# A change to a kernel

A Trainium2 kernel in raw Bass. Each change is traced through the code before it is run; then its result is given, and at the end why.

## The inputs

From the reference program:

~~~python
D_MODEL = 2048
BATCH = 1
SEQ = 256
DEPTH = 1
HEAD_DIM = 128
N_HEADS_DSA = 8
N_HEADS_MOBA = 8
KV_LATENT = 256
IDX_HEADS = 16
IDX_DIM = 64
DSA_TOPK_MAX = 256
MOBA_BLOCK = 256
MOBA_TOPK_MAX = 3
N_MEM = 256
N_HEADS_MEM = 4
D_FF = -(-8 * D_MODEL // (3 * 256)) * 256
ATTN_Q_BLOCK = 128
MOBA_Q_BLOCK = 64
DSA_WIDTH = N_HEADS_DSA * HEAD_DIM
MOBA_WIDTH = N_HEADS_MOBA * HEAD_DIM
MEM_WIDTH = N_HEADS_MEM * HEAD_DIM
SPLIT_SIZES = (DSA_WIDTH, KV_LATENT, IDX_HEADS * IDX_DIM, IDX_DIM, IDX_HEADS,
               MOBA_WIDTH, MOBA_WIDTH, MOBA_WIDTH, D_MODEL, D_MODEL)
IN_WIDTH = sum(SPLIT_SIZES)
ALPHA = (2.0 * DEPTH) ** 0.25
BETA = (8.0 * DEPTH) ** -0.25
LN_EPS = 1e-5
D_MIX = D_MODEL
D_FOURIER = D_MIX // 2
N_FOURIER_GROUPS = 4
FOURIER_GROUP = D_FOURIER // N_FOURIER_GROUPS
D_MLSTM = D_MIX - D_FOURIER
N_MLSTM_HEADS = 4
HEAD_V = D_MLSTM // N_MLSTM_HEADS
HEAD_QK = HEAD_V // 2
D_QK = N_MLSTM_HEADS * HEAD_QK
N_GATES = 4 * N_MLSTM_HEADS
CHUNK = 64
def setup_inputs(seed=0):
    out = dict(first_inputs(seed))
    for name, value in second_inputs(seed + 1).items():
        if name != "x":
            out[name + "_2"] = value
    return out
def setup_inputs(seed=0):
    import zlib
    import numpy as np
    out = dict(_drawn_inputs(seed))
    spreads = {}
    factors = {'b_gate': 8.0,
     'kv_norm_g': 8.0,
     'idx_k_norm_g': 8.0,
     'idx_k_norm_b': 8.0,
     'norm1_w_2': 8.0,
     'mlstm_norm_w_2': 28.144,
     'norm2_w_2': 8.0,
     'b_conv_2': 8.0,
     'norm_f_w_2': 7.681}
    for name, (base, spread) in spreads.items():
        noise = np.random.default_rng([zlib.crc32(name.encode()), seed]).standard_normal(out[name].shape)
        drawn = base * np.exp(spread * noise) if base else spread * noise
        out[name] = __import__('jax').numpy.asarray(drawn.astype(out[name].dtype))
    for name, factor in factors.items():
        out[name] = (out[name] * factor).astype(out[name].dtype)
    return out
~~~

## The kernel

This version passes the check below. Parts that the changes do not touch are left out, as marked.

~~~python
from contextlib import ExitStack
import numpy as np
import concourse.bass as bass
from concourse import mybir
F32 = mybir.dt.float32
F32R = mybir.dt.float32r
BF16 = mybir.dt.bfloat16
I32 = mybir.dt.int32
ALU = mybir.AluOpType
ACT = mybir.ActivationFunctionType
AX_X = mybir.AxisListType.X
P = 128
S = 256
T = S // P
D = 2048
# ... lines 16 to 25 left out
FC = FF // 512
LH = 4
DV = 256
# ... lines 29 to 39 left out
def block_of(x, n, kt):
    first = S * kt + skew(n, kt)
    return x[:, first:first + S]
def blocks_of(x, n, b):
    first, step = 2 * b * S + skew(n, 2 * b), S + skew(n, 2 * b + 1) - skew(n, 2 * b)
# ... lines 45 to 62 left out
CH, _ = starts(CHUNKS)
SRC, _ = starts(WIDE)
COL, NCOL = starts(COLS)
TURNS_DONE = [(SRC[name] + size) // 4 for name, size in WIDE]
ADA_OUT, ADA_UP, ADA_DOWN = 2, 6, 2
assert 4 * ADA_OUT + FC * ADA_UP + (FT // 4) * ADA_DOWN == ADA
BLOCKS = [(0, 0, 0, 256, 0), (0, 1, 128, 256, 256), (1, 0, 0, 128, 384), (1, 1, 0, 256, 512)]
class Order:
    def __init__(self, eng, sem):
        self.eng, self.sem, self.n, self.i, self.per = eng, sem, 0, None, 0
    def mark(self, ins):
        ins.then_inc(self.sem, 1)
        self.n += 1
# ... lines 76 to 82 left out
def at(first, i=None, per=0):
    return first if i is None else i * per + first
def two_blocks(nc, x, xt, memt, stream, w_ada, cols, rows, ln_g, ln_b, norm_f, c_row, gate_bias, dft, out):
    with ExitStack() as ctx:
        def sem(name):
            return ctx.enter_context(nc.semaphore(name))
        place = [16512]
        def sb(name, shape, dt=F32, offset=None):
            here = place[0] if offset is None else offset
            if offset is None:
                size = int(np.prod(shape[1:])) * (2 if dt == BF16 else 4)
                place[0] += -(-size // 32) * 32
            return nc.alloc_sbuf_tensor_at(name, shape, dt, offset=here)
# ... lines 96 to 109 left out
        at_pool = place[0] + SHIFT + (at_shi - place[0]) % 1024
        at_pool2 = at_pool + 49152
# ... lines 112 to 170 left out
        dlo = [sb("dlo1", [P, 4, S], F32R, at_pool2 + 4096 - SHIFT), sb("dlo2", [P, 4, S], F32R, at_pool2 + 28672 + 1024 - SHIFT)]
        silu = sb("silu", [P, 1024], F32, at_pool2 - SHIFT)
        conv = sb("conv", [P, 2, 1024], F32, at_pool2 + 4096)
        diags = [sb("diag1", [P, KT, P], F32, at_pool2), sb("diag2", [P, KT, P], F32, at_pool2 + 12288)]
        gates_in_rows = [gate_row, sb("gate_row2", [P, D], F32, at_pool2 + 20480)]
        xn = sb("xn", [P, T, D], F32, at_pool)
        modulated = sb("modulated", [P, 2, 512], F32, at_pool + 16384)
        so = sb("so", [P, 8, S], F32, at_pool + 16384)
        lq = sb("lq", [P, LH, S], F32, at_pool + 24576)
        lk = sb("lk", [P, LH, S], F32, at_pool + 28672)
# ... lines 181 to 187 stand in the diff
        lcols = sb("lcols", [P, 2, 16], F32, at_pool2 + 31808)
        gbias = sb("gbias", [P, 1], F32, at_pool2 + 31936)
        lx = sb("lx", [P, 768], F32, at_pool)
        le = sb("le", [P, 768], F32, at_pool + 3072)
        lp = sb("lp", [P, 768], F32, at_pool + 6144)
        lh = sb("lh", [P, T, DV], F32, at_pool + 9216)
        fy = sb("fy", [P, 2, 2 * S], F32, at_pool)
        l_squares = sb("l_squares", [P, DV], F32, at_pool + 13312)
# ... lines 196 to 203 left out
        ps = ctx.enter_context(nc.psum_tensor("ps", [P, 8, 512], F32))
# ... lines 205 to 208 left out
        def misc(n, w=1):
            return small[:, 80 + n:80 + n + w]
# ... lines 211 to 214 left out
        weights_used = sem("weights_used")
        pair_read = [sem(f"pair_read{p}") for p in range(2)]
# ... lines 217 to 222 left out
        late_landed = sem("late_landed")
# ... lines 224 to 288 left out
        l_num = sem("l_num")
        l_h = sem("l_h")
        l_sq = sem("l_sq")
        l_hn = sem("l_hn")
# ... lines 293 to 299 stand in the diff
        diag_ready = sem("diag_ready")
        gate_T = sem("gate_T")
        gate_ready = sem("gate_ready")
        out_ready = sem("out_ready")
        out_landed = sem("out_landed")
        act_order = sem("act_order")
        dve_order = sem("dve_order")
        def through(g, half=2):
            return 2 * g + half
        def pair(c):
# ... lines 310 to 315 stand in the diff
            sp.dma_start(xT[:, 0:4], xt[:, 0:4]).then_inc(xT_landed[0], 16)
            sp.dma_start(raw[0][:, D // 2:D], stream[0, :, D // 2:D]).then_inc(raw_landed[0], 16)
            for s in range(1, 4):
                sp.dma_start(xT[:, 4 * s:4 * s + 4], xt[:, 4 * s:4 * s + 4]).then_inc(xT_landed[s], 16)
# ... lines 320 to 333 left out
        def _(pool):
# ... lines 335 to 362 left out
            first = 4 * ADA_OUT
            ada_turns(2, first // 2, 2)
            power(2, 1)
            power(3, 1)
            power(4, 1)
# ... lines 368 to 374 stand in the diff
            pool.memset(lv[:, :, :, DV:DV + 2], 1.0).then_inc(built, 1)
            pool.wait_ge(built, 14)
            for d, st, t0, t1, c0 in BLOCKS:
                sign = 1 if d == 0 else -1
                pool.affine_select(out=tri[:, c0:c0 + t1 - t0], in_=tri[:, c0:c0 + t1 - t0], compare_op=ALU.is_ge,
                                   fill=0.0, base=sign * (t0 - P * st), pattern=[[sign, t1 - t0]],
# ... lines 381 to 383 left out
            def gate_diagonals(n, first):
                gate = mod[:, first:first + KT].rearrange("p (k o) -> p k o", o=1).to_broadcast([P, KT, P])
# ... lines 386 to 397 left out
        def _(act):
            order = Order(act, act_order)
            act.dma_start(raw[0][:, 0:D // 2], stream[0, :, 0:D // 2]).then_inc(first_half_landed, 16)
# ... lines 401 to 404 left out
            def upper(g, i=None, per=0):
                if g >= G:
                    return
                for half in range(2):
# ... lines 409 to 413 left out
                    if h >= 4:
                        act.wait_ge(weights_used, at(h - 3, i, 2 * per))
                    act.activation(whi[:, h % 4], raw[g % 4][:, 1024 * half:1024 * half + 1024], ACT.Copy)\
                       .then_inc(hi_ready, 1)
            def x_first_upper(b):
                if b % 2 == 0:
                    act.wait_ge(xT_landed[b // 2], 16)
                act.activation(blocks_of(xhi, 1, b), xT[:, 2 * b:2 * b + 2], ACT.Copy).then_inc(xhi_ready, 1)
# ... lines 422 to 442 left out
            def read_out(c, g, dst, func=ACT.Copy, half=2, i=None, per=0):
                act.wait_ge(weights_used, at(through(g, half), i, 2 * per))
                if i is not None:
                    params_in_place()
                act.activation(dst, pair(c), func).then_inc(pair_read[c % 2], 1)
            def read_out_rows(c, g, dst, func=ACT.Copy, half=2):
                act.wait_ge(weights_used, through(g, half))
                act.activation(dst, ps[:, 2 * (c % 2):2 * (c % 2) + 2, :], func).then_inc(pair_read[c % 2], 1)
# ... lines 451 to 463 left out
            act.wait_ge(pair_read[CH["latent"] % 2], reads(CH["latent"]))
            for t in range(T):
                act.activation(idx_r[:, t, 0:LATENT], ckv[:, t], ACT.Square, accum_out=misc(t)).then_inc(ck_squared, 1)
# ... lines 467 to 470 left out
            act.activation(ckhi[:].rearrange("p c t -> p (c t)"), ps[:, 4], ACT.Copy).then_inc(ckhi_ready, 1)
            act.wait_ge(small_T, 2)
            act.activation(kiT[:], ps[:, 5, 0:S], ACT.Copy).then_inc(ki_ready, 1)
# ... lines 474 to 508 left out
            with act.Fori(0, 2) as i:
                for q in range(4):
                    g = g0 + 2 * q
                    for j in range(2):
                        act.activation(qs[:, j], qk[:, at(8 * j + q, i, 4)], ACT.Copy).then_inc(qv_ready, 1)
# ... lines 514 to 516 left out
                    for j in range(2):
                        for t, (k0, k1) in enumerate(((0, 128), (128, 384))):
                            act.wait_ge(att_max, at(4 * q + 2 * j + t + 1, i, 16))
                            act.activation(att_e[:, j, k0:k1], att_s[:, j, k0:k1], ACT.Exp, bias=misc(8 + 2 * j + t),
                                           accum_out=misc(12 + 2 * j + t)).then_inc(att_exp, 1)
                    upper(g + 2, i, 8)
                    for j in range(2):
                        act.wait_ge(att_T, at(2 * q + j + 1, i, 8))
                        act.activation(att_pT[:, j], ps[:, 6 + j, 0:384], ACT.Copy).then_inc(att_pT_ready, 1)
# ... lines 526 to 538 left out
            with act.Fori(0, 2) as i:
                for unit in range(2):
                    g, c = g0 + 8 * unit, c0 + 3 * unit
                    gate(0, lambda m: gate_a[:, at(4 * unit + m, i, 8)], c - 3, i).then_inc(sig_ready, 1)
                    for s in range(8):
                        upper(g + s + 1, i, 16)
                        if s == 5:
                            act.wait_ge(weights_used, at(through(g + s), i, 32))
                            gate(1, lambda m: pair(c + 1)[:, S * m:S * m + S], c - 1, i).then_inc(pair_read[(c + 1) % 2], 1)
            def wide_start(name, n_ln=None):
                act.wait_ge(weights_used, through(AT[name] - 1))
# ... lines 550 to 552 left out
            def first_turn(src, hi=shi):
                for s in range(4):
                    act.activation(hi[:, s], src[:, s], ACT.Copy).then_inc(shi_ready, 1)
            def later_turns(name, src, n0, turns, hi=shi):
                g0 = AT[name] + 4 * n0
                def turn(i):
                    for s in range(4):
                        act.activation(hi[:, s], src[:, at(4 * n0 + s, i, 4)], ACT.Copy).then_inc(shi_ready, 1)
# ... lines 561 to 566 left out
            def squares(src, counts, centred, rows=(0, 1), dst=None):
                for t in rows:
                    act.wait_ge(mean_ready if centred else res_ready, counts[t])
                    bias = misc(2 + t) if centred else 0.0
                    act.activation(ps[:, 4 * t:4 * t + 4].rearrange("p b n -> p (b n)") if dst is None else dst[:], src[:, t],
                                   ACT.Square, bias=bias, accum_out=misc(4 + t)).then_inc(sq_ready, 1)
# ... lines 573 to 577 left out
            act.wait_ge(weights_used, through(AT["out1"] - 1))
            def mem_request(part):
                act.dma_start(mem_part[:], memt[:, 8 * part:8 * part + 8]).then_inc(mem_landed, 16)
            def mem_upper(part):
                act.wait_ge(mem_landed, 16 * part + 16)
                for q in range(2):
                    k = 8 * part + 4 * q
                    act.activation(mhi[:, k:k + 4], mem_part[:, 4 * q:4 * q + 4], ACT.Copy).then_inc(mhi_ready, 1)
# ... lines 586 to 613 left out
            for h in range(HEADS_MEM):
                act.wait_ge(m_max, h + 1)
                for t in range(T):
                    act.activation(mem_p[:, h, S * t:S * t + S], ps[:, 4 + h, S * t:S * t + S], ACT.Exp, bias=misc(8 + 2 * h + t),
                                   scale=HD ** -0.5, accum_out=misc(24 + 2 * h + t)).then_inc(m_exp, 1)
# ... lines 619 to 621 left out
            for h in range(HEADS_MEM):
                act.wait_ge(m_T, h + 1)
                act.activation(mem_pT[:, h], ps[:, spare + h % 2], ACT.Copy).then_inc(m_pT, 1)
# ... lines 625 to 628 left out
            for h in range(HEADS_MEM):
                act.wait_ge(m_o, h + 1)
                act.activation(shi[:, h], ps[:, 4 + h, 0:S], ACT.Copy).then_inc(shi_ready, 1)
# ... lines 632 to 636 left out
            with act.Fori(0, FC) as i:
                for s in range(8):
                    upper(g0 + s + 1, i, 8)
                    if s == 3:
                        act.wait_ge(weights_used, at(through(g0 + s), i, 16))
                        act.wait_ge(pair_read[(c0 + 1) % 2], at(reads(c0 - 1), i, 1))
                        act.activation(silu[:], pair(c0), ACT.Silu).then_inc(pair_read[c0 % 2], 1)
# ... lines 644 to 649 left out
            act.wait_ge(pair_read[(c0 + 1) % 2], reads(c0 + 2 * FC - 1))
# ... lines 651 to 669 left out
            for n in range(8):
                upper(g0 + n + 1)
                if n % 4 == 3:
                    c = CH["lstm_v"] + n // 4
                    act.wait_ge(weights_used, through(g0 + n))
# ... lines 675 to 679 left out
                    ins.then_inc(pair_read[c % 2], 1)
            act.wait_ge(g_stab, 1)
            act.activation(g_m[:], g_m[:], ACT.Exp, scale=-1.0).then_inc(g_floor, 1)
            def l_squared(h):
                for t in range(T):
# ... lines 685 to 687 left out
                    act.activation(l_squares[:], lh[:, t], ACT.Square, accum_out=misc(16 + t)).then_inc(l_sq, 1)
            for n in range(4):
                name = "lstm_o" if n < 2 else "fourier"
# ... lines 691 to 695 left out
                upper(g0 + 3)
                upper(g0 + 4)
                act.wait_ge(l_x, n + 1)
                act.activation(le[:], lx[:], ACT.Exp, scale=-1.0).then_inc(l_e, 1)
# ... lines 700 to 717 stand in the diff
                act.activation(gates_in_rows[n][:], ps[:, 4:8].rearrange("p b n -> p (b n)"), ACT.Copy).then_inc(gate_ready, 1)
            wide_start("out2")
            gate_rows(0)
            act.wait_ge(mix_f, LH)
            act.wait_ge(mix_m, 2 * LH)
            first_turn(mixT)
            for s in range(4):
                upper(AT["out2"] + s + 1)
            later_turns("out2", mixT, 1, 3)
# ... lines 727 to 729 left out
            def middle_tap(q, i):
                act.wait_ge(weights_used, at(through(g0 + 4 * q + 3), i, 16))
# ... lines 732 to 740 left out
            def silu_of_first(i):
                act.wait_ge(pair_read[c0 % 2], at(reads(c0), i, 1))
# ... lines 743 to 773 left out
        def _(dve):
            order = Order(dve, dve_order)
            def rest(g, i=None, per=0):
                if g >= G:
                    return
                for half in range(2):
                    h = 2 * g + half
                    dve.wait_ge(hi_ready, at(h + 1, i, 2 * per))
                    dve.tensor_tensor(wlo[:, h % 4], raw[g % 4][:, 1024 * half:1024 * half + 1024], whi[:, h % 4].bitcast(F32),
                                      ALU.subtract).then_inc(lo_ready, 1)
# ... lines 784 to 820 left out
            dve.wait_ge(weights_used, through(g0 + 2))
            dve.wait_ge(built, 11)
            order.mark(dve.tensor_copy(kw[:], ps[:, 0:2, LATENT:wide_n]))
            dve.tensor_copy(ckv[:], ps[:, 0:2, 0:LATENT]).then_inc(pair_read[0], 1)
            dve.wait_ge(ck_squared, 2)
            dve.tensor_scalar(var(0, 0, 2), misc(0, 2), 1.0 / LATENT, LN_EPS, ALU.mult, ALU.add).then_inc(var_ready, 1)
# ... lines 827 to 838 left out
            dve.tensor_scalar(var(1, 0, 2), misc(6, 2), 1.0 / IDX_DIM, LN_EPS, ALU.mult, ALU.add).then_inc(var_ready, 1)
# ... lines 840 to 851 left out
            for t in range(T):
                for n in range(2):
                    dve.tensor_tensor(kn[:, t, IDX_DIM * n:IDX_DIM * n + IDX_DIM], kc[:, t],
                                      row[:, LATENT + IDX_DIM:LATENT + 2 * IDX_DIM], ALU.add).then_inc(kn_ready, 1)
            rest(g0 + 5)
            dve.wait_ge(ckhi_ready, 1)
            dve.tensor_tensor(cklo[:].rearrange("p c t -> p (c t)"), ps[:, 4], ckhi[:].rearrange("p c t -> p (c t)").bitcast(F32),
                              ALU.subtract).then_inc(cklo_ready, 1)
# ... lines 860 to 961 left out
            def later_turns(name, src, n0, turns, ada0=None, hi=shi, lo=slo):
                g0, k0 = AT[name] + 4 * n0, SRC[name] + 4 * n0
# ... lines 964 to 1004 left out
            def norm_rows(n, job, beside=None):
                dve.wait_ge(ln_landed, 32 * (n + 1))
                for t in range(T):
# ... lines 1008 to 1015 left out
                    for d0, d1 in ((0, D),) if t == 0 else ((0, D // 2), (D // 2, D)):
                        dve.scalar_tensor_tensor(out=res[:, t, d0:d1], in0=res[:, t, d0:d1], scalar=rstd(job + t),
                                                 in1=beta[:, d0:d1], op0=ALU.mult, op1=ALU.add).then_inc(res_ready, 1)
            def rms_rows(squared, job, last=False):
                for t in range(T):
                    dve.wait_ge(sq_ready, squared + t + 1)
                    dve.tensor_scalar(var(job + t), misc(4 + t), 1.0 / D, RMS_EPS, ALU.mult, ALU.add).then_inc(var_ready, 1)
# ... lines 1023 to 1030 left out
            def scales(first, norm):
                dve.scalar_tensor_tensor(out=scale_col[:], in0=mod[:, first:first + KT], scalar=1.0,
                                         in1=col[:, COL[norm]:COL[norm] + KT], op0=ALU.add, op1=ALU.mult).then_inc(mod_ready, 1)
            def add_gated(n, g, gate_row):
                for t in range(T):
                    if t == 0:
                        dve.wait_ge(first_rows_done, TURNS_DONE[n])
                    else:
                        dve.wait_ge(weights_used, through(g))
# ... lines 1040 to 1042 left out
                    dve.tensor_tensor(res[:, t], res[:, t], xn[:, t], ALU.add).then_inc(res_ready, 1)
            def mem_rest(part):
                for q in range(2):
                    k = 8 * part + 4 * q
                    dve.wait_ge(mhi_ready, 2 * part + q + 1)
# ... lines 1048 to 1068 left out
            for h in range(HEADS_MEM):
# ... lines 1070 to 1072 left out
                dve.tensor_scalar(misc(8 + 2 * h, 2), misc(32 + 2 * h, 2), -HD ** -0.5, None, ALU.mult).then_inc(m_max, 1)
# ... lines 1074 to 1084 left out
            for h in range(HEADS_MEM):
                dve.wait_ge(shi_ready, SRC["o_mem"] + h + 1)
                dve.tensor_tensor(slo[:, h], ps[:, 4 + h, 0:S], shi[:, h].bitcast(F32), ALU.subtract).then_inc(slo_ready, 1)
# ... lines 1088 to 1092 left out
            def up_tiles(it, i=None):
                g, c = g0 + 8 * it, c0 + 2 * it
                for s in range(8):
                    rest(g + s + 1, i, 8)
                    if s == 7:
                        if i is None:
                            first_turn("down1", hid, dhi, dlo[0])
                        dve.wait_ge(weights_used, at(through(g + s), i, 16))
                        dve.wait_ge(pair_read[c % 2], at(reads(c), i, 1))
                        dve.tensor_tensor(hid[:, bass.ds(at(4 * it, i, 4), 4)].rearrange("p k t -> p (k t)"), pair(c + 1), silu[:],
                                          ALU.mult).then_inc(pair_read[(c + 1) % 2], 1)
# ... lines 1104 to 1120 left out
            dve.wait_ge(weights_used, through(AT["lstm_gates"]))
            dve.wait_ge(late_landed, 32)
# ... lines 1123 to 1127 left out
            ins.then_inc(pair_read[c % 2], 1)
            dve.wait_ge(pair_read[c % 2], reads(c))
# ... lines 1130 to 1135 left out
            dve.tensor_scalar(g_e[:], g_e[:], 1.0, None, ALU.add).then_inc(g_one, 1)
# ... lines 1137 to 1152 left out
            dve.tensor_tensor(g_m[:], g_sum[:], g_max[:], ALU.add).then_inc(g_stab, 1)
# ... lines 1154 to 1156 left out
            def exponents(h):
                dve.wait_ge(l_bc, h + 1)
                for d, st, t0, t1, c0 in BLOCKS:
                    n = 8 * d + 4 * st + h
                    ins = dve.tensor_scalar(lx[:, c0:c0 + t1 - t0], ps[:, 4, S * d + t0:S * d + t1], lcols[:, 0, n:n + 1], 0.0,
                                            ALU.subtract, ALU.max)
                ins.then_inc(l_x, 1)
            def decayed(h):
                dve.wait_ge(l_e, h + 1)
                order.mark(dve.tensor_tensor(le[:], le[:], tri[:], ALU.mult))
                order.wait()
                dve.wait_ge(l_st, h + 1)
                for d, st, t0, t1, c0 in BLOCKS:
                    ins = dve.scalar_tensor_tensor(out=lp[:, c0:c0 + t1 - t0], in0=ps[:, 5, S * st + t0:S * st + t1],
                                                   scalar=HD ** -0.5, in1=le[:, c0:c0 + t1 - t0], op0=ALU.mult, op1=ALU.mult)
# ... lines 1172 to 1178 stand in the diff
                order.wait()
                order.mark(dve.tensor_tensor(misc(32, 4), misc(28, 4), floors[:, :, h], ALU.max))
                order.wait()
# ... lines 1182 to 1191 stand in the diff
                dve.tensor_scalar(var(10 + h, 0, 2), misc(16, 2), 1.0 / DV, RMS_EPS, ALU.mult, ALU.add).then_inc(var_ready, 1)
                dve.wait_ge(rstd_ready, 11 + h)
                for t in range(T):
                    dve.tensor_scalar(lh[:, t], lh[:, t], rstd(10 + h, t), None, ALU.mult).then_inc(l_hn, 1)
            def head_gated(h):
                c = CH["lstm_o"] + h // 2
                dve.wait_ge(pair_read[c % 2], reads(c))
                dve.wait_ge(l_hT, h + 1)
                for v in range(2):
                    k = 2 * h + v
# ... lines 1202 to 1213 stand in the diff
                if n == 0:
                    dve.wait_ge(g_cols_T, 1)
                    dve.tensor_copy(lcols[:].rearrange("p a n -> p (a n)"), ps[:, 6, 0:32]).then_inc(g_cols, 1)
                    dve.wait_ge(g_cols, 1)
                    dve.wait_ge(built, 19)
                else:
                    head_sums(n - 1)
                rest(g + 2)
                if n >= 1:
                    head_norm(n - 1)
# ... lines 1224 to 1233 stand in the diff
            head_gated(LH - 1)
            mirrored(2)
            mirrored(3)
            dve.wait_ge(mix_f, LH)
            first_turn("out2", mixT)
            rests_of_first_turn("out2")
            later_turns("out2", mixT, 1, 3)
            dve.wait_ge(gate_ready, 1)
            add_gated(3, AT["up2"] - 1, gates_in_rows[0])
# ... lines 1243 to 1246 left out
            dve.memset(misc(40), 0.0).then_inc(conv_done, 1)
            g0, c0 = AT["up2"], CH["up2"]
            def side_taps(q, side, i):
# ... lines 1250 to 1262 left out
                if side == 1:
                    ins.then_inc(pair_read[(c0 + q) % 2], 1)
            def beside(s, i):
                if s % 4 < 2:
                    side_taps(s // 4, s % 4, i)
                if s == 6:
                    dve.wait_ge(silu_ready, at(1, i, 1))
                    dve.wait_ge(pair_read[(c0 + 1) % 2], at(reads(c0 + 1), i, 1))
# ... lines 1271 to 1294 left out
        def _(pe):
# ... lines 1296 to 1311 left out
            def bank_pair(c, i=None, per=0):
                if c >= 2:
                    pe.wait_ge(pair_read[c % 2], at(c // 2, i, per))
            def product(g, half, c, form, left, k0, ks, width, first, last, i=None, per=0, fresh=None):
                h = 2 * g + half
                if fresh is not None:
                    pe.wait_ge(xlo_ready, 8 * (fresh - 1) + max(2 + 2 * (c % 2), (k0 + ks + 1) // 2))
# ... lines 1319 to 1321 left out
                for k in range(ks):
                    kt = k0 + k
                    begins, ends = first and k == 0, last and k == ks - 1
# ... lines 1325 to 1334 left out
                ins.then_inc(weights_used, 1)
# ... lines 1336 to 1343 left out
            def wide_tile(g, k, s, i=None, left=(shi, slo), first=False, reads_of=(), sources_in_banks=False):
# ... lines 1345 to 1351 left out
                for n_step, (half, t) in enumerate(steps):
# ... lines 1353 to 1357 left out
                    if first and t == 0:
                        for c in reads_of:
                            if c % 2 == half:
                                pe.wait_ge(pair_read[half], reads(c))
                    for a, w in ((hi, whi), (hi, wlo), (lo, whi)):
                        for n in range(2):
                            ins = pe.matmul(ps[:, 4 * t + 2 * half + n], a[:, s, P * t:P * t + P],
                                            w[:, h % 4, 512 * n:512 * n + 512], start=first and a is hi and w is whi, stop=False,
                                            skip_group_check=True)
                    if n_step == 3 or (s < 3 and n_step == 1):
                        ins.then_inc(weights_used, 1)
                    elif s == 3 and n_step == 2:
                        ins.then_inc(weights_used, 1)
                    elif s == 3 and n_step == 1:
                        ins.then_inc(first_rows_done, 1)
            def wide(name, turns, left=(shi, slo), reads_of=(), sources_in_banks=False):
                g0, k0 = AT[name], SRC[name]
# ... lines 1375 to 1404 left out
            for s in range(8):
                if s % 4 == 0:
                    bank_pair(c + s // 4)
                pe.wait_ge(pair_read[(CH["q_idx"] + s // 4) % 2], reads(CH["q_idx"] + s // 4))
# ... lines 1409 to 1429 left out
            with pe.Fori(0, 2) as i:
                for q in range(4):
# ... lines 1432 to 1434 left out
                    for n in range(4):
                        product(g0 + 2 * q + n // 2, n % 2, c, "T", tokens(1), 8 * (q % 2) + 2 * n, 2, 512, q % 2 == 0 and n == 0,
                                q % 2 == 1 and n == 3, i, 8)
                        if n == 0:
                            pe.wait_ge(qv_ready, at(4 * q + 4, i, 16))
                            pe.wait_ge(att_free, at(2 * q + 1, i, 8))
                            for j, k0 in enumerate((24, 16)):
                                key = qk[:, at(k0 + q, i, 4)]
                                pe.matmul(ps[:, 4 + j, 0:128], qs[:, j, 0:128], key[:, 0:128], start=True, stop=True,
                                          skip_group_check=True)
                                pe.matmul(ps[:, 4 + j, 128:384], qs[:, j, 128:256], key, start=True, stop=True,
                                          skip_group_check=True).then_inc(att_scores, 1)
# ... lines 1447 to 1453 left out
                        if n == 3:
                            for j in range(2):
                                pe.wait_ge(att_pT_ready, at(2 * q + j + 1, i, 8))
                                pe.matmul(ps[:, 4 + j, 0:S], vs[:, j, 0], att_pT[:, j, 0:256], start=True, stop=False,
                                          skip_group_check=True)
                                pe.matmul(ps[:, 4 + j, P:S], vs[:, j, 1], att_pT[:, j, 256:384], start=False, stop=True,
                                          skip_group_check=True).then_inc(att_o, 1)
# ... lines 1461 to 1481 left out
            def scores_beside(half):
                if half == 0:
                    pe.wait_ge(pair_read[CH["q_mem"] % 2], reads(CH["q_mem"]))
# ... lines 1485 to 1505 left out
            pe.wait_ge(pair_read[CH["v_mem"] % 2], reads(CH["v_mem"]))
# ... lines 1507 to 1536 left out
            def l_products(h):
                if h == 0:
                    pe.wait_ge(built, 19)
                    pe.wait_ge(late_landed, 32)
                else:
                    pe.wait_ge(mix_m, 2 * h)
                pe.matmul(ps[:, 4], sel[:, h], g_max[:].rearrange("h d t -> h (d t)"), start=True, stop=True,
                          skip_group_check=True).then_inc(l_bc, 1)
                for st in range(T):
                    ins = pe.matmul(ps[:, 5, S * st:S * st + S], lk[:, h, P * st:P * st + P], lq[:, h], start=True, stop=True,
                                    skip_group_check=True)
                ins.then_inc(l_st, 1)
            def l_values(h):
                pe.wait_ge(l_p, h + 1)
                for d in range(2):
                    for t in range(T):
# ... lines 1553 to 1562 stand in the diff
                pe.wait_ge(l_hn, 2 * h + 2)
                for v in range(2):
                    for t in range(T):
                        ins = pe.transpose(ps[:, 5, S * v + P * t:S * v + P * t + P], lh[:, t, P * v:P * v + P], ident[:])
# ... lines 1567 to 1573 left out
                    if half == 5:
                        l_products(n)
                return step
            for n in range(4):
# ... lines 1578 to 1600 stand in the diff
            f_tokens(2)
            f_tokens(3)
            f_width(0)
            f_width(1)
# ... lines 1605 to 1607 left out
            def gate_rows(n):
                pe.wait_ge(diag_ready, n + 1)
                for k in range(KT):
                    ins = pe.matmul(ps[:, 4 + k // 4, P * (k % 4):P * (k % 4) + P], ones[:], diags[n][:, k], start=True, stop=True,
                                    skip_group_check=True)
# ... lines 1613 to 1616 left out
            pe.wait_ge(mix_f, LH)
# ... lines 1618 to 1628 left out
def tiles_by_chunk(w):
    k, n = w.shape
    return w.reshape(k // 512, 4, P, n // 512, 512).transpose(3, 0, 2, 1, 4).reshape(n // 512, k // 512, P, D)
# ... lines 1632 to 1637 left out
def weight_stream(a):
    flat = lambda w: w.reshape(-1, P, D)
    w_in, w_in2 = a["w_in"][0], a["w_in_2"]
# ... lines 1641 to 1643 left out
    for name, width in (("q_dsa", 1024), ("c_kv", 256), ("q_idx", 1024), ("k_idx", 80), ("q_m", 1024), ("k_m", 1024),
                        ("v_m", 1024), ("ga", D), ("gb", D)):
        o[name] = w_in[:, n:n + width]
        n += width
    side = [tiles_by_chunk(w) for w in (a["w_o_dsa"][0], o["gb"], a["w_o_moba"][0])]
    gates = np.concatenate(side, axis=1)
    up1 = tiles_by_chunk(a["w_ffn_in"][0])
    up1 = np.concatenate([up1[:FC], up1[FC:]], axis=1)
    up2 = tiles_by_chunk(a["w_up_2"])
    up2 = np.concatenate([up2[:FC], up2[FC:]], axis=1)
    few = LATENT + IDX_DIM + IDX_HEADS
    latent = np.zeros((6, P, 1024), w_in.dtype)
    rows = np.concatenate([o["c_kv"], o["k_idx"]], axis=1).reshape(KT, P, few)
# ... lines 1657 to 1662 stand in the diff
        tiles_of_latent(a["w_uv"][0].transpose(1, 0, 2).reshape(LATENT, 1024)),
# ... lines 1664 to 1670 stand in the diff
    import concourse.bacc as bacc
    from concourse.bass_utils import run_bass_kernel_spmd
    a = {k: np.asarray(v) for k, v in inputs.items()}
    def columns(v):
        return v.reshape(-1, P).T
    def blocks_of_tokens(v):
        return v.reshape(S, KT, P).transpose(2, 1, 0)
    slopes = np.array([2.0 ** (-8.0 * (n + 1) / HEADS) for n in range(HEADS)], np.float32)
    turn = np.arange(S)
# ... lines 1680 to 1686 stand in the diff
    arrays = {
        "x": a["x"][0],
        "xt": blocks_of_tokens(a["x"][0]),
        "memt": blocks_of_tokens(a["mem"][0]),
        "stream": weight_stream(a),
        "w_ada": np.ascontiguousarray(a["w_ada_2"].T).reshape(ADA, P, D),
        "cols": np.concatenate(
            [columns(a["b_gate"][0]), columns(a["b_ada_2"]), columns(a["norm1_w_2"]), columns(a["norm2_w_2"]),
             columns(a["mlstm_norm_w_2"]), columns(a["w_conv_2"]), columns(a["b_conv_2"]),
             np.broadcast_to(slopes, (P, HEADS))], axis=1),
        "rows": np.concatenate([a["kv_norm_g"], a["idx_k_norm_g"], a["idx_k_norm_b"]], axis=1),
# ... lines 1698 to 1712 left out
~~~

## The check

Each version is built for the chip and then run in the instruction-level simulator with its race detector on. The run must end, and the outputs must be finite and agree with the reference within bounds. A version can fail by a data race, a semaphore race, a deadlock, NaN or inf, wrong values, a read of memory that it has not written, or a refusal by the build. The simulator fills memory that was never written with NaN and refuses most reads of bytes that still belong to an earlier tile.

## Change 1, to the kernel above

~~~diff
--- before.py
+++ after.py
@@ -181,7 +181,9 @@
         mixT = sb("mixT", [P, KT, S], F32, at_pool + 32768)
         uf = sb("uf", [P, T, 1024], F32, at_pool2)
         lv = sb("lv", [P, T, LH, DV + 2], F32, at_pool2 + 8192)
-        dftc = sb("dftc", [P, T, 768], F32, at_pool2 + 16448)
+        dftc = sb("dftc", [P, 768], F32, at_pool2 + 16448)
+        uf_late = sb("uf_late", [P, 512], F32, at_pool2 + 19520)
+        fa_late = sb("fa_late", [P, 2, S], F32, at_pool + 14336)
         fa = [sb(f"fa{h}", [P, 2, S], F32, at_pool2 + 22592 + 2048 * h if h < 2 else at_end + 2048 * (h - 2)) for h in range(4)]
         tri = sb("tri", [P, 768], F32, at_pool2 + 26688)
         sel = sb("sel", [LH, LH, P], F32, at_pool2 + 29760)
@@ -293,7 +295,9 @@
         l_hT = sem("l_hT")
         mix_m = sem("mix_m")
         f_first = sem("f_first")
+        uf_copied = sem("uf_copied")
         f_copied = sem("f_copied")
+        f_halved = sem("f_halved")
         f_second = sem("f_second")
         f_read = sem("f_read")
         mix_f = sem("mix_f")
@@ -310,6 +314,8 @@
             return ps[:, 2 * (c % 2):2 * (c % 2) + 2, :].rearrange("p b n -> p (b n)")
         def reads(c):
             return c // 2 + 1
+        def bank_of(h):
+            return (2 * (CH["fourier"] + h // 2) + h % 2) % 4
         block = ctx.enter_context(nc.Block())
         @block.sync
         def _(sp):
@@ -368,7 +374,7 @@
             power(5, 1)
             ada_turns(first + 2, (ADA - first - 2) // 2, 2)
             pool.wait_ge(ada_used, ADA)
-            pool.dma_start(dftc[:], dft.rearrange("(t p) n -> p t n", p=P)).then_inc(late_landed, 16)
+            pool.dma_start(dftc[:], dft).then_inc(late_landed, 16)
             pool.dma_start(gbias[:], gate_bias).then_inc(late_landed, 16)
             pool.memset(tri[:], 1.0).then_inc(built, 1)
             pool.memset(sel[:], 0.0).then_inc(built, 1)
@@ -700,18 +706,23 @@
                 if n < 2:
                     read_out(c, g0 + 3, tiles4(so, 4 * n), ACT.Sigmoid)
                 else:
-                    read_out_rows(c, g0 + 3, uf[:, :, 512 * (n - 2):512 * (n - 2) + 512])
+                    act.wait_ge(weights_used, through(g0 + 3))
+                    if n == 3:
+                        act.wait_ge(pair_read[CH["fourier"] % 2], reads(CH["fourier"]))
+                    act.activation(uf_late[:], ps[:, 2 * (c % 2) + 1], ACT.Copy).then_inc(uf_copied, 1)
             for h in range(4):
                 act.wait_ge(f_first, h + 1)
-                act.activation(fa[h][:].rearrange("p f k -> p (f k)"), ps[:, h], ACT.Copy).then_inc(f_copied, 1)
+                if h >= 2:
+                    act.wait_ge(f_halved, h - 1)
+                act.activation(fa_late[:, h % 2], ps[:, bank_of(h), S:2 * S], ACT.Copy).then_inc(f_copied, 1)
                 if h == 1:
                     l_squared(LH - 1)
             for h in range(4):
                 act.wait_ge(f_second, h + 1)
                 if h >= 2:
                     act.wait_ge(mix_f, h - 1)
-                act.activation(fy[:, h % 2], ps[:, h], ACT.Copy).then_inc(f_read, 1)
-                ends = ps[:, h, 0:2 * P + 2].rearrange("p (f k) -> p f k", f=2)[:, :, 0:P + 1:P]
+                act.activation(fy[:, h % 2], ps[:, bank_of(h)], ACT.Copy).then_inc(f_read, 1)
+                ends = ps[:, bank_of(h), 0:2 * P + 2].rearrange("p (f k) -> p f k", f=2)[:, :, P // 2:P + 1:P // 2]
                 act.activation(mixT[:, 2 * h:2 * h + 2, 0:P + 1:P], ends, ACT.Copy).then_inc(f_read, 1)
             def gate_rows(n):
                 act.wait_ge(gate_T, n + 1)
@@ -1172,7 +1183,7 @@
                 ins.then_inc(l_p, 1)
             def head_sums(h):
                 dve.wait_ge(l_num, h + 1)
-                order.mark(dve.tensor_copy(misc(24, 4), ps[:, 4, 0:4]))
+                order.mark(dve.tensor_copy(misc(24, 4).rearrange("p (b o) -> p b o", o=1), ps[:, 4:8, DV:DV + 1]))
                 order.wait()
                 order.mark(dve.scalar_tensor_tensor(out=misc(28, 4), in0=misc(24, 4), scalar=-1.0, in1=misc(24, 4), op0=ALU.mult,
                                                     op1=ALU.max))
@@ -1182,10 +1193,10 @@
                 order.mark(dve.reciprocal(misc(36, 4), misc(32, 4)))
                 order.wait()
                 for t in range(T):
-                    order.mark(dve.tensor_scalar(lh[:, t], ps[:, 6, S * t:S * t + DV], misc(36 + t), None, ALU.mult))
+                    order.mark(dve.tensor_scalar(lh[:, t], ps[:, 4 + t, 0:DV], misc(36 + t), None, ALU.mult))
                 order.wait()
                 for t in range(T):
-                    dve.scalar_tensor_tensor(out=lh[:, t], in0=ps[:, 7, S * t:S * t + DV], scalar=misc(38 + t), in1=lh[:, t],
+                    dve.scalar_tensor_tensor(out=lh[:, t], in0=ps[:, 6 + t, 0:DV], scalar=misc(38 + t), in1=lh[:, t],
                                              op0=ALU.mult, op1=ALU.add).then_inc(l_h, 1)
             def head_norm(h):
                 dve.wait_ge(l_sq, 2 * h + 2)
@@ -1202,12 +1213,27 @@
                     dve.scalar_tensor_tensor(out=mixT[:, 8 + k], in0=ps[:, 5, S * v:S * v + S],
                                              scalar=col[:, COL["norm_m"] + k:COL["norm_m"] + k + 1], in1=so[:, k], op0=ALU.mult,
                                              op1=ALU.mult).then_inc(mix_m, 1)
+            def halves_of_tokens(n):
+                c = CH["fourier"] + n
+                early = ps[:, 2 * (c % 2)]
+                dve.wait_ge(uf_copied, n + 1)
+                dve.tensor_tensor(uf[:, 0, 512 * n:512 * n + 512], early, uf_late[:], ALU.add)
+                dve.tensor_tensor(uf[:, 1, 512 * n:512 * n + 512], early, uf_late[:], ALU.subtract)                   .then_inc(pair_read[c % 2], 1)
+            def halves_of_width(h):
+                early = ps[:, bank_of(h), 0:S]
+                dve.wait_ge(f_copied, h + 1)
+                dve.tensor_tensor(fa[h][:, 0], early, fa_late[:, h % 2], ALU.add)
+                dve.tensor_tensor(fa[h][:, 1], early, fa_late[:, h % 2], ALU.subtract).then_inc(f_halved, 1)
             def mirrored(h):
                 dve.wait_ge(f_read, 2 * h + 2)
-                cosines = fy[:, h % 2, 0:2 * P + 2].rearrange("p (f k) -> p f k", f=2)[:, :, 1:P]
+                cosines = fy[:, h % 2, 0:2 * P + 2].rearrange("p (f k) -> p f k", f=2)
                 sines = fy[:, h % 2, 2 * P + 2:2 * S].rearrange("p (f k) -> p f k", f=2)
-                dve.tensor_tensor(mixT[:, 2 * h:2 * h + 2, 1:P], cosines, sines, ALU.subtract)
-                dve.tensor_tensor(mixT[:, 2 * h:2 * h + 2, S - 1:P:-1], cosines, sines, ALU.add).then_inc(mix_f, 1)
+                half = P // 2
+                for first, cos0, sin0, count in ((1, 0, half - 1, half), (2, half + 1, 0, half - 1)):
+                    cos, sin = cosines[:, :, cos0:cos0 + count], sines[:, :, sin0:sin0 + count]
+                    dve.tensor_tensor(mixT[:, 2 * h:2 * h + 2, first:P:2], cos, sin, ALU.subtract)
+                    ins = dve.tensor_tensor(mixT[:, 2 * h:2 * h + 2, S - first:P:-2], cos, sin, ALU.add)
+                ins.then_inc(mix_f, 1)
             for n in range(4):
                 g = AT["lstm_o"] + 4 * n
                 rest(g + 1)
@@ -1224,10 +1250,17 @@
                 rest(g + 3)
                 if n >= 1:
                     head_gated(n - 1)
+                if n == 3:
+                    halves_of_tokens(0)
                 rest(g + 4)
                 exponents(n)
                 decayed(n)
+            halves_of_tokens(1)
+            halves_of_width(0)
+            halves_of_width(1)
             head_sums(LH - 1)
+            halves_of_width(2)
+            halves_of_width(3)
             head_norm(LH - 1)
             mirrored(0)
             mirrored(1)
@@ -1553,10 +1586,7 @@
                         mine = [b for b in BLOCKS if b[0] == d and b[2] <= P * t < b[3]]
                         for n, (_, st, t0, _, c0) in enumerate(mine):
                             q = c0 + P * t - t0
-                            pe.matmul(ps[:, 6 + d, S * t:S * t + DV], lp[:, q:q + P], lv[:, st, h, 0:DV], start=t == 0 and n == 0,
-                                      stop=n == len(mine) - 1, skip_group_check=True)
-                            o = 2 * d + t
-                            ins = pe.matmul(ps[:, 4, o:o + 1], lp[:, q:q + P], lv[:, st, h, DV:DV + 1], start=o == 0 and n == 0,
+                            ins = pe.matmul(ps[:, 4 + 2 * d + t, 0:DV + 1], lp[:, q:q + P], lv[:, st, h, 0:DV + 1], start=n == 0,
                                             stop=n == len(mine) - 1, skip_group_check=True)
                 ins.then_inc(l_num, 1)
             def l_transposed(h):
@@ -1578,23 +1608,28 @@
                 name, form = ("lstm_o", "T") if n < 2 else ("fourier", "N")
                 chunk(AT[name] + 4 * (n % 2), CH[name] + n % 2, form, tokens(4), beside=heads_beside(n))
             def f_tokens(h):
+                c = CH["fourier"] + h // 2
+                pe.wait_ge(pair_read[c % 2], reads(c))
                 for f in range(2):
-                    for st in range(T):
-                        ins = pe.matmul(ps[:, h, S * f:S * f + S], uf[:, st, S * h + P * f:S * h + P * f + P],
-                                        dftc[:, st, 2 * S:3 * S], start=f == 0 and st == 0, stop=st == 1, skip_group_check=True)
+                    o = ps[:, bank_of(h), S * f:S * f + S]
+                    for part in range(2):
+                        left = uf[:, part, S * h + P * f:S * h + P * f + P]
+                        if part == 0:
+                            ins = pe.matmul(o[:, 64:192], left, dftc[:, 512:640], start=f == 0, stop=f == 1, skip_group_check=True)
+                        else:
+                            for outer in range(2):
+                                ins = pe.matmul(o[:, 192 * outer:192 * outer + 64], left, dftc[:, 640 + 64 * outer:704 + 64 * outer],
+                                                start=False, stop=f == 1, skip_group_check=True)
                 ins.then_inc(f_first, 1)
             def f_width(h):
-                pe.wait_ge(f_copied, h + 1)
+                pe.wait_ge(f_halved, h + 1)
                 for part, k0, width in ((0, 0, P + 1), (1, P + 1, P - 1)):
                     for fo in range(2):
-                        for fi in range(2):
-                            o = 2 * (P + 1) * part + width * fo
-                            ins = pe.matmul(ps[:, h, o:o + width], dftc[:, fi, S * part + P * fo:S * part + P * fo + P],
-                                            fa[h][:, fi, k0:k0 + width], start=part + fo + fi == 0, stop=fi == 1,
-                                            skip_group_check=True)
+                        o = 2 * (P + 1) * part + width * fo
+                        ins = pe.matmul(ps[:, bank_of(h), o:o + width], dftc[:, 2 * P * part + P * fo:2 * P * part + P * fo + P],
+                                        fa[h][:, fo, k0:k0 + width], start=part + fo == 0, stop=part + fo == 2,
+                                        skip_group_check=True)
                 ins.then_inc(f_second, 1)
-            for c in (CH["fourier"], CH["fourier"] + 1):
-                pe.wait_ge(pair_read[c % 2], reads(c))
             f_tokens(0)
             f_tokens(1)
             l_values(LH - 1)
@@ -1657,6 +1692,9 @@
     for k in range(KT):
         latent[k // 3, :, few * (k % 3):few * (k % 3) + few] = rows[k]
     latent = latent.reshape(3, 2, P, 1024).transpose(0, 2, 1, 3)
+    w_out2 = a["w_out_2"]
+    even_and_odd = w_out2[:1024].reshape(4, P, 2, D).transpose(0, 2, 1, 3).reshape(1024, D)
+    w_out2 = np.concatenate([even_and_odd, w_out2[1024:]], axis=0)
     parts = [
         flat(latent), flat(tiles_by_chunk(o["q_idx"])), flat(tiles_by_chunk(o["v_m"])),
         tiles_of_latent(a["w_uk"][0].transpose(2, 0, 1).reshape(LATENT, 1024)),
@@ -1664,7 +1702,7 @@
         flat(tiles_by_chunk(o["q_dsa"])), flat(tiles_by_chunk(o["q_m"])), flat(tiles_by_chunk(o["k_m"])),
         flat(tiles_by_chunk(o["ga"])), flat(gates), flat(a["w_out"][0]), flat(kv[0]), flat(tiles_by_chunk(a["w_q_mem"][0])), flat(kv[1]), flat(a["w_o_mem"][0]), flat(up1),
         flat(a["w_ffn_out"][0]), tile_of_gates(w_in2[:, 4096:4112]), flat(tiles_by_chunk(w_in2[:, 1024:4096])),
-        flat(tiles_by_chunk(w_in2[:, 0:1024])), flat(a["w_out_2"]), flat(up2), flat(a["w_down_2"]),
+        flat(tiles_by_chunk(w_in2[:, 0:1024])), flat(w_out2), flat(up2), flat(a["w_down_2"]),
     ]
     return np.concatenate(parts, axis=0)
 def kernel(**inputs):
@@ -1680,7 +1718,8 @@
     angle = 2 * np.pi * (np.outer(turn, turn) % S) / S
     root = S ** 0.5
     cosines, sines = np.cos(angle) / root, np.sin(angle) / root
-    wave = np.concatenate([cosines, sines, cosines[:, 0:P + 1], sines[:, 1:P]], axis=1)
+    wave = np.concatenate([cosines[:P, 0::2], cosines[:P, 1::2], sines[:P, 0::2], sines[:P, 1::2],
+                           cosines[:P, 0:P + 2:2], sines[:P, 2:P:2], cosines[:P, 1:P:2], sines[:P, 1:P:2]], axis=1)
     gate_bias = np.zeros((4, 32, 1), np.float32)
     gate_bias[:, 0:LH, 0] = a["b_gates_2"].reshape(4, LH)
     gate_bias = gate_bias.reshape(P, 1)
~~~

### Trace

1. Hunks in order.
- Tiles: `dftc` shrinks to [P,768]; `uf_late` at pool2+19520 and `fa_late` at pool+14336 are new.
- Semaphores `uf_copied`, `f_halved`; helper `bank_of`.
- Pool's DMA of `dft` loses its rearrange.
- ACT: copies only the late token bank and the late half of each f-bank; Fourier banks go through `bank_of`; `ends` takes new columns.
- DVE `head_sums`: denominators come from column DV of banks 4 to 7, numerators from the same banks.
- DVE: `halves_of_tokens`, `halves_of_width`, a new `mirrored`, and their places in the order.
- PE: `l_values` is one 257-column matmul; `f_tokens` and `f_width` are rewritten.
- Host: `w_out2` rows permuted, `wave` rebuilt.

2. Bytes. `lv` is 2·4·258·4 = 8256, ending at 16448. `dftc` takes 3072, to 19520; `uf_late` 2048, to 21568; `fa[0]` starts at 22592. `fa_late` spans 14336 to 16384, after `l_squares` (13312+1024) and before `so` at 16384. It lies in the tail of `xn`. The tiles of lines 196–203 are left out, so an overlap there cannot be judged. No overlap is printed among the simultaneously live tiles.

3. Does an earlier owner still use `uf_late`'s bytes? Pool waits `ada_used, ADA` before the late tiles; DVE waits `built, 19` at n = 0, and ACT waits `l_x, n + 1`, which DVE raises after that. ACT's first write at n = 2 is therefore behind Pool's work. Later owners: `diag2` ends at 20480 and `gate_row2` starts there. Their start conditions are left out, but diagonals must already respect `uf` and `dftc`, whose reads finish after those of `uf_late`.

4. `uf_late` is a single buffer. n = 2: ACT waits `weights_used`, copies bank 2(c%2)+1, raises `uf_copied` to 1. DVE at n = 3 reads the early bank and `uf_late`; only the subtract raises `pair_read`. n = 3: ACT waits `pair_read[CH["fourier"] % 2]` at `reads(CH["fourier"])` before overwriting. Could the unmarked add still be reading? The Trainium skill's VectorE page says the queue is strict FIFO and the next op does not start until the pipe empties, so the add has ended before the subtract completes. The same fact covers PE's reading of `uf[:, 0]` behind that increment. The page's warning about same-engine stale reads does not apply, as the subtract does not read the add's output.

5. Pair count: the old `read_out_rows` gave one increment per chunk; DVE now gives one. Because DVE waited for `uf_copied`, that increment means both banks have been read.

6. Deadlock at n = 3? DVE waits `uf_copied` 1, whose ACT instruction is at the end of n = 2 and needs chunk 2's weights; `rest` has supplied those. PE's `l_products(3)` needs `mix_m` 6, from `head_gated(2)`, placed before `halves_of_tokens(0)`. ACT's n = 3 then needs `l_x` 4, from `exponents(3)` just after it. No circle.

7. Tail. PE `f_tokens(0)` and `(1)` need the first pair's read; `l_values(3)` needs `l_p` 4; `f_tokens(2)` needs `halves_of_tokens(1)`. ACT copies h = 0, 1, then `l_squared(3)`, which needs `l_h` from `head_sums(3)`. DVE reaches that after widths 0 and 1, needing `f_copied` 2 only. ACT then handles h = 2 with `f_halved` ≥ 1 and h = 3 with ≥ 2, the correct last readers of slots 0 and 1. Widths 2 and 3 follow, then `head_norm(3)` with `l_sq` 8 available. `fy` for h = 2 waits `mix_f` 1, from `mirrored(0)`. It drains.

8. Banks. `bank_of(0), (1)` are the pair of chunk `fourier`; `(2), (3)` the other pair. `f_tokens(h)` waits for precisely that pair, and the matching `uf` columns S·h lie in the same chunk's 512. ACT reads columns S:2S first, then DVE columns 0:S after `f_copied`, so the two engines do not meet in the bank. `f_width` writes after `f_halved`. ACT then reads after `f_second`.

9. Written bits in `f_tokens`: start only on the first matmul (f = 0, part 0), clearing the bank. Columns 64:192, 0:64, 192:256 and the same plus 256 are each written once with bits clear, hence overwritten. `f_width` likewise starts once and writes 0:129, 129:258, 258:385, 385:512, each once. Missing stops on early regions change nothing here: each of these matmuls has `skip_group_check=True`, and the PSUM page says `last_mm` has no observable effect on hardware. `wide_tile` also never stops.

10. First transform. `wave` columns: cos even 0:128, cos odd 128:256, sin even 256:384, sin odd 384:512; then cos k=0,2..128 (65) and sin 2..126 (63) at 512:640, cos odd at 640:704, sin odd at 704:768. Adding 128 to the token index multiplies by (-1)^k, so even k use the sum (part 0), odd k the difference. Output: 0:64 odd cos, 64:129 even cos, 129:192 even sin, 192:256 odd sin; all cos in 0:129, all sin after. That matches `k0` and widths P+1, P-1.

11. Second transform. `fa[h][:, 0]` is the sum of channel halves, used with even output columns; `[:, 1]` with odd. Partition p of tile 2h+fo is channel 2p+fo. The host's `reshape(4, P, 2, D).transpose(0, 2, 1, 3)` orders rows group, parity, p: a match.

12. `mirrored`: first pass cos 0:64 (k = 1..127), sin 63:127 (odd), targets 1,3..127 and 255..129, 64 each. Second: cos 65:128 (k = 2..126), sin 0:63, targets 2..126 and 254..130, 63 each. `ends` takes positions 64 and 128, k = 0 and 128, into 0 and 128. All 256 tokens are covered, and `mix_f` follows the last op.

13. `l_values`: N = 257 fits one bank, and `memset(lv[..., DV:DV + 2], 1.0)` supplies column DV. Each (d,t) owns bank 4+2d+t with start at its first block: t=0,d=0 one block, t=1,d=0 two, d=1 two then one. Does bank 4 or 5 still hold unread scores? `l_p` follows the DVE reads of both. Bank 6's gate columns were copied before `exponents(0)`. `head_sums` reads four columns in order 2d+t, as before; banks 4+t and 6+t pair with `misc(36+t)` and `misc(38+t)`. The transpose into bank 5 waits `l_hn`, after those reads.

14. Operands: each new DVE add takes one PSUM and one SBUF tensor; `mirrored`'s two SBUF inputs both start at partition 0. ACT reads PSUM and writes SBUF. Pool touches no PSUM. The declared shape of `dft` is left out; the printed DMA needs [128,768], which `wave` is.

15. Forecast: no fault follows from the printed lines. The riskiest new access is ACT's second write of `uf_late`, closed by `act.wait_ge(pair_read[CH["fourier"] % 2], reads(CH["fourier"]))`. Remaining doubt lies in the unseen tiles near `fa_late` and the unseen diagonal waits. A pass is expected.

Verdict before the run: it passes the check (chance of passing: 85 in 100).

### Result

The version passed the check. It also gave the right result on a Trainium2 chip.

## Why change 1 passed

A near version deadlocked:

~~~text
DeadlockException: Deadlock detected!
simulate(): machine quiescent with 15 timeline(s) still parked — deadlock:
  Core 0: PE waits for DVE, DVE waits for ACT, ACT waits for PE.
  The program has branches, so an instruction said to be still to come may never run.
  Core 0: PE is stuck at I-11520 (EventSemaphore, just before kernel.py:1362): pair_read1 (Sem109) is 31 and must be >= 32.
~~~

From that version to this one:

~~~diff
--- before.py
+++ after.py
@@ -297,5 +297,4 @@
         f_first = sem("f_first")
         uf_copied = sem("uf_copied")
-        uf_ready = sem("uf_ready")
         f_copied = sem("f_copied")
         f_halved = sem("f_halved")
@@ -710,5 +709,5 @@
                     act.wait_ge(weights_used, through(g0 + 3))
                     if n == 3:
-                        act.wait_ge(uf_ready, 1)
+                        act.wait_ge(pair_read[CH["fourier"] % 2], reads(CH["fourier"]))
                     act.activation(uf_late[:], ps[:, 2 * (c % 2) + 1], ACT.Copy).then_inc(uf_copied, 1)
             for h in range(4):
@@ -1216,8 +1215,9 @@
                                              op1=ALU.mult).then_inc(mix_m, 1)
             def halves_of_tokens(n):
-                early = ps[:, 2 * ((CH["fourier"] + n) % 2)]
+                c = CH["fourier"] + n
+                early = ps[:, 2 * (c % 2)]
                 dve.wait_ge(uf_copied, n + 1)
                 dve.tensor_tensor(uf[:, 0, 512 * n:512 * n + 512], early, uf_late[:], ALU.add)
-                dve.tensor_tensor(uf[:, 1, 512 * n:512 * n + 512], early, uf_late[:], ALU.subtract).then_inc(uf_ready, 1)
+                dve.tensor_tensor(uf[:, 1, 512 * n:512 * n + 512], early, uf_late[:], ALU.subtract)                   .then_inc(pair_read[c % 2], 1)
             def halves_of_width(h):
                 early = ps[:, bank_of(h), 0:S]
@@ -1609,5 +1609,6 @@
                 chunk(AT[name] + 4 * (n % 2), CH[name] + n % 2, form, tokens(4), beside=heads_beside(n))
             def f_tokens(h):
-                pe.wait_ge(uf_ready, h // 2 + 1)
+                c = CH["fourier"] + h // 2
+                pe.wait_ge(pair_read[c % 2], reads(c))
                 for f in range(2):
                     o = ps[:, bank_of(h), S * f:S * f + S]
~~~

The change takes out the call of `read_out_rows`, which gave each Fourier chunk its one increment of `pair_read[c % 2]`. The code's rule is that PE waits on running totals: `bank_pair(c)` needs `c // 2`, and other waits need `reads(c)`. A chunk that is never credited leaves its parity one short for good.

The passing version moves the credit to DVE: the subtract in `halves_of_tokens` ends with `.then_inc(pair_read[c % 2], 1)`. DVE runs it after `uf_copied`, so both the late bank (copied by ACT) and the early bank (read by DVE) have been read. The same increment frees `uf_late` for ACT's n = 3 copy and admits `f_tokens`.

The near version raised `uf_ready` there instead. Its own Fourier waits were met by `uf_ready`, but `pair_read` got no credit. The message shows `pair_read1` at 31 against 32, one short. PE parks at that wait, DVE waits for ACT and ACT waits for PE. Which later wait it is, the message does not name; likely `bank_pair`. By the same lines `pair_read0` is also one short, though PE is shown stopped on the other.

The trace in hindsight. Step 5 decided it: one old increment per chunk, "DVE now gives one". The closing step names the `uf_late` rewrite as riskiest, while the near version broke on the pair count.

Step 4 is false where it quotes "the next op does not start until the pipe empties" as general: the VectorE page adds that an op which is not held starts earlier. The add and subtract share start partition 0, so that drain cannot be assumed. Nor does that page state the strict FIFO that the step credits to it. The pass does not prove the page's wording.

Steps 2, 3 and 14 rest partly on left-out lines (tiles near `fa_late`, diagonal waits, the shape of `dft`); step 3's "must already respect" is a guess. The simulator pass and the correct chip result show no fault there.

To carry over. When a copy that credits a running count of bank reads is split between two engines or removed, check that each chunk still gives exactly one increment of that same semaphore, after the last read; a new private semaphore does not satisfy later waits on the old total.
